# A change to a kernel

A Trainium2 kernel in raw Bass. Each change is traced through the code before it is run; then its result is given, and at the end why.

## The inputs

From the reference program:

~~~python
D_MODEL = 1024
BATCH = 1
SEQ = 256
DEPTH = 1
DEC_BATCH = 1
DEC_SEQ = 512
PAST_LEN = 128
D_REC = 512
N_REC_HEADS = 8
REC_HEAD = D_REC // N_REC_HEADS
CONV_W = 4
CONV_LEFT = 2
LRU_C = 8.0
D_SGU = 512
N_SGU_HEADS = 8
SGU_HEAD = D_SGU // N_SGU_HEADS
CHUNK = 128
D_MIX = D_REC + D_SGU
D_IN = 2 * D_REC + 2 * D_SGU
N_GROUPS = 4
N_EXP_PER_GROUP = 4
N_EXPERTS = N_GROUPS * N_EXP_PER_GROUP
TOP_K = 2
D_EXPERT = 512
D_PLE = 256
EPS = 1e-6
kernel_name = "hymba_style_rglru_sgu_hiermoe_encoder"
~~~

The reference program's inputs, by name, type and shape:

~~~text
x_prompt: float32 [1, 256, 1024]
x_sample: float32 [1, 512, 1024]
p_prompt: float32 [1, 1, 256, 256]
p_sample: float32 [1, 1, 512, 256]
g_mix: float32 [1, 1024]
w_in: float32 [1, 1024, 2048]
conv_w: float32 [1, 4, 512]
conv_b: float32 [1, 512]
lru_w_a: float32 [1, 2, 8, 64, 64]
lru_b_a: float32 [1, 2, 512]
lru_w_x: float32 [1, 2, 8, 64, 64]
lru_b_x: float32 [1, 2, 512]
lru_lambda: float32 [1, 2, 512]
sgu_ln_g: float32 [1, 512]
sgu_ln_b: float32 [1, 512]
sgu_w_s: float32 [1, 8, 128, 128]
sgu_b_s: float32 [1, 8, 128]
g_rec_out: float32 [1, 512]
g_sgu_out: float32 [1, 512]
w_out: float32 [1, 1024, 1024]
g_ffn: float32 [1, 1024]
w_router_group: float32 [1, 1024, 4]
b_router_group: float32 [1, 4]
w_router_expert: float32 [1, 1024, 16]
b_router_expert: float32 [1, 16]
w_exp_gate: float32 [1, 16, 1024, 512]
w_exp_up: float32 [1, 16, 1024, 512]
w_exp_down: float32 [1, 16, 512, 1024]
g_ple: float32 [1, 1024]
w_ple_gate: float32 [1, 1024, 1024]
w_ple_proj: float32 [1, 256, 1024]
g_final: float32 [1024]
~~~

## The kernel

This version passes the check below. Parts that the changes do not touch are left out, as marked.

~~~python
from contextlib import ExitStack
# ... lines 2 to 7 stand in the diff
ACT = mybir.ActivationFunctionType
AX = mybir.AxisListType
P = 128
D = 1024
KD = D // P
NPROMPT, NSAMPLE = 256, 512
NTOK = NPROMPT + NSAMPLE
NT = NTOK // P
SEGS = [(0, NPROMPT), (NPROMPT, NSAMPLE)]
DR = 512
C4 = DR // P
NH = 8
HD = DR // NH
NG, NEG = 4, 4
NE = NG * NEG
# ... lines 23 to 28 left out
MAX_OVER = 2 * NTOK // CAP
# ... lines 30 to 34 left out
CONV_W, CONV_B, B_A, B_X, LAM, G_REC, G_SGU, B_S = 0, 16, 20, 28, 36, 44, 48, 52
NPAR = 60
def hybrid_encoder_kernel(nc, x_prompt, x_sample, p_prompt, p_sample, g_mix, w_in, conv_w, conv_b, lru_w_a,
                          lru_b_a, lru_w_x, lru_b_x, lru_lambda, sgu_ln_g, sgu_ln_b, sgu_w_s, sgu_b_s,
                          g_rec_out, g_sgu_out, w_out, g_ffn, w_router_group, b_router_group,
                          w_router_expert, b_router_expert, w_exp_gate, w_exp_up, w_exp_down, g_ple,
                          w_ple_gate, w_ple_proj, g_final, y_prompt, y_sample):
    n2_dram = nc.dram_tensor("n2_scratch", (NTOK, D), F32, kind="Internal").ap()
    y_dram = nc.dram_tensor("y_scratch", (NSLOT, D), F32, kind="Internal").ap()
    def token_rows(prompt, sample, i):
        src, at = (prompt, i) if i < 2 else (sample, i - 2)
        return src[at * P:(at + 1) * P, :]
    with ExitStack() as ctx:
        def sb(name, shape, dt=F32):
# ... lines 49 to 60 stand in the diff
        early = ring[:, 5, :]
        wbd = early[:, 0:2048]
        w_s = early[:, 2048:3072].rearrange("p (h s) -> p h s", h=NH)
# ... lines 64 to 70 stand in the diff
        gr = regN[:, 0:C4 * NTOK].rearrange("p (c t) -> p c t", c=C4)
        TR, TI, A0, TT, HF = (regR[:, j * NTOK:(j + 1) * NTOK] for j in range(5))
        xc = regX[:, :].rearrange("p (c t) -> p c t", c=C4)
        ident = sb("ident", [P, P])
        zeros = sb("zeros", [P, 512])
        ones = sb("ones", [P, 2])
        gB = sb("gB", [P, D])
        par_rows = regR[0:NPAR, 0:P]
        chan = sb("chan", [P, NPAR])
        wr = sb("wr", [P, KD, NG + NE])
        br = sb("br", [P, NG + NE])
        tri = sb("tri", [P, P], BF16)
        onesb = sb("onesb", [P, P], BF16)
        tokid = sb("tokid", [P, NT, 2], BF16)
        iota = sb("iota", [P, CAP])
        iota16 = sb("iota16", [P, NE])
        iota4 = sb("iota4", [P, 4])
        small = sb("small", [P, 400])
        rankm = sb("rankm", [P, NE + 2, NT])
        table = sb("table", [P, 64], I32)
        slots = sb("slots", [P, 2, NT], I32)
        idsi = sb("idsi", [P, 2, 2], I32)
        idsf = sb("idsf", [P, 2, 2])
# ... lines 94 to 97 left out
        def tiny(n):
            at = taken[0]
# ... lines 100 to 105 left out
        at = 0
# ... lines 107 to 120 left out
        gF = regR[:, 2048:2048 + D]
        pp_sb = [ring[:, 0, n * 512:(n + 1) * 512] if n < 8 else ring[:, 3, (n - 4) * 512:(n - 3) * 512] for n in range(2 * NT)]
        silu = regR[:, 0:F4 * CAP].rearrange("p (f s) -> p f s", f=F4)
        hid = regR[:, F4 * CAP:2 * F4 * CAP].rearrange("p (f s) -> p f s", f=F4)
        bank = [ctx.enter_context(nc.psum_tensor(f"bank{b}", [P, 512], F32)) for b in range(8)]
        x_in = [sem(f"x_in{i}") for i in range(NT)]
        ring_in = [sem(f"ring_in{s}") for s in range(6)]
# ... lines 128 to 130 left out
        filled = sem("filled")
# ... lines 132 to 140 left out
        us_sq, us_rstd, us_scaled = sem("us_sq"), sem("us_rstd"), sem("us_scaled")
        rec_y, rec_sq, rec_g = sem("rec_y"), sem("rec_sq"), sem("rec_g")
# ... lines 143 to 148 stand in the diff
        last_over = sem("last_over")
        onehot_ready, ids_full, ids_ready = sem("onehot_ready"), sem("ids_full"), sem("ids_ready")
# ... lines 151 to 158 left out
        p_in = sem("p_in")
        moe_added = sem("moe_added")
# ... lines 161 to 167 stand in the diff
        fillers = [[f"v{2 * j + a}" for a in range(2)] for j in range(3)]
        fillers += [[f"u{2 * j + a}" for a in range(2)] for j in range(3)]
        fillers += [[f"mix{hh}" for hh in range(NH)], [f"gr{c}{s}" for c in range(C4) for s in range(2)]]
# ... lines 171 to 183 stand in the diff
                groups += [(f"n2T{i - 1}{j}", "act" if j else "dve") for j in range(2)]
            if i >= 2:
                groups += [(f"route{i - 2}", "dve")]
        groups += [("rank", "dve")]
        number = {name: n for n, (name, _) in enumerate(groups)}
        drain_count, seen = {}, {"act": 0, "dve": 0}
        for name, who in groups:
            seen[who] += 1
            drain_count[name] = seen[who]
        NGROUP = len(groups)
# ... lines 194 to 201 left out
        for n, (name, who) in enumerate(late):
# ... lines 203 to 207 left out
        def ps(name):
            return bank[number[name] % 8]
        def wait_full(eng, name):
            eng.wait_ge(filled, number[name] + 1)
        def wait_drained(eng, name):
            eng.wait_ge(act_drained if drainer[name] == "act" else dve_drained, drain_count[name])
        def wait_bank(pe, name):
            n = number[name]
            if n >= 8 and not NGROUP <= n < NGROUP + 8:
                wait_drained(pe, allgroups[n - 8][0])
        class Chain:
            def __init__(self, eng, s):
                self.eng, self.sem, self.n = eng, s, 0
            def link(self, ins):
                self.n += 1
                ins.then_inc(self.sem, 1)
                self.eng.wait_ge(self.sem, self.n)
        ssum, rstd = tiny(6 * 3), tiny(6 * 3)
        fsum, frstd = tiny(6), tiny(6)
        bn, mv, lvar, lrstd = tiny(6 * NT), tiny(2 * NT), tiny(NT), tiny(NT)
        usum, urstd, rsum, rrstd = tiny(NT), tiny(NT), tiny(NT), tiny(NT)
        hb = tiny(16)
        nlam, lab, lexp, lden, ls, ls2, lpoly, sp = (tiny(8) for _ in range(8))
# ... lines 231 to 234 left out
        def tiny(n):
            at = taken[0] - first
            taken[0] += n
            assert at + n <= 5 * NTOK - 2900
            return regR[:, 2900 + at:2900 + at + n]
        logit = tiny(NT * 20).rearrange("p (i n) -> p i n", i=NT)
        gmax, gidx, gsum, gtop = tiny(NT), tiny(NT), tiny(NT), tiny(NT)
        gsh, gexp, gone = (tiny(NT * 4).rearrange("p (i n) -> p i n", i=NT) for _ in range(3))
        el, el2, one1, one2, cand = (tiny(NT * 4).rearrange("p (i n) -> p i n", i=NT) for _ in range(5))
        e16 = tiny(NT * NE).rearrange("p (i g e) -> p i g e", i=NT, g=NG)
        m1, m2, i1, i2, xe, den = (tiny(NT) for _ in range(6))
        work = [regR[:, j * 160:j * 160 + NT * NE] for j in range(10)]
        oh1, oh2, chose, prefix, rank, slotm, lt = (w.rearrange("p (i e) -> p i e", i=NT) for w in work[:7])
        pick = work[7].rearrange("p (i e) -> p i e", i=NT)
        choseb = sb("choseb", [P, NT * NE], BF16)
        nexp, over, incl, excl, base = (tiny(NE) for _ in range(5))
        oq = regR[:, 1600:1600 + 4 * NE].rearrange("p (q e) -> p q e", q=4)
        ojn = regR[:, 1700:1700 + MAX_OVER * NE].rearrange("p (j e) -> p j e", j=MAX_OVER)
        oj2 = regR[:, 1900:1900 + MAX_OVER * NE].rearrange("p (j e) -> p j e", j=MAX_OVER)
        jexp, jfirst, jcnt = (tiny(MAX_OVER) for _ in range(3))
        T_NUM, T_EXP, T_COUNT = 0, 1, 16
        def yg(n):
            b = n % NYG
# ... lines 258 to 263 stand in the diff
            for i in range(NT):
                sp.dma_start(h[:, i, :], token_rows(x_prompt, x_sample, i)).then_inc(x_in[i], 16)
                if i == 0:
                    sp.dma_start(gB[:], g_mix[0].partition_broadcast(P)).then_inc(gB_in, 16)
            def load_in(s, col):
                sp.dma_start(slot3(s), w_in[:, col:col + DR].rearrange("(k p) n -> p k n", p=P)).then_inc(ring_in[s], 16)
            rows = lambda w, pat, **kw: w.rearrange(pat, **kw)
            for at_row, src in ((CONV_W, rows(conv_w, "k (c p) -> (k c) p", p=P)), (CONV_B, rows(conv_b, "o (c p) -> (o c) p", p=P)),
                                (B_A, rows(lru_b_a, "d (c p) -> (d c) p", p=P)), (B_X, rows(lru_b_x, "d (c p) -> (d c) p", p=P)),
                                (LAM, rows(lru_lambda, "d (c p) -> (d c) p", p=P)), (G_REC, rows(g_rec_out, "o (c p) -> (o c) p", p=P)),
                                (G_SGU, rows(g_sgu_out, "o (c p) -> (o c) p", p=P)), (B_S, sgu_b_s)):
                sp.dma_start(par_rows[at_row:at_row + src.shape[0], :], src).then_inc(par_in, 16)
            load_in(0, 0)
            sp.wait_ge(consts, 1)
            for g, src in enumerate((lru_w_a, lru_w_x)):
                for d in range(2):
                    for half in range(2):
                        lo = half * HD
# ... lines 282 to 299 stand in the diff
            for j in range(2):
                cols = slice(j * 512, (j + 1) * 512)
                sp.dma_start(more_rows[0:whole * P, cols].rearrange("(a p) d -> p a d", p=P),
                             zeros[:, :].unsqueeze(1).to_broadcast([P, whole, 512])).then_inc(zeroed, 16)
                sp.dma_start(more_rows[whole * P:, cols], zeros[0:MAX_OVER * CAP - whole * P, :]).then_inc(zeroed, 16)
            sp.wait_ge(v_ready, NT)
# ... lines 306 to 311 stand in the diff
                w = src[bass.ds(e, 1), :, :].rearrange("a r n -> (a r) n")
                dst = ring[:, s, :].rearrange("p (k n) -> p k n", k=F4) if src is w_exp_down else slot3(s)
                sp.dma_start(dst, w.rearrange("(k p) n -> p k n", p=P)).then_inc(ring_in[s], 16)
            def load_expert(par, e, waits):
# ... lines 316 to 325 stand in the diff
                    gu, down = [(gu_full, 2 * done)], [(yhi_full, done), (thi_full, done)]
                    load_expert(par, 2 * i + par, (gu, gu, down))
            sp.wait_ge(routed, 1)
            more = sp.value_load(table[0:1, T_NUM:T_NUM + 1], min_val=0, max_val=MAX_OVER)
            with sp.If(more > 0):
                with sp.Fori(0, more) as j:
                    e = sp.value_load(table[0:1, bass.ds(j + T_EXP, 1)], min_val=0, max_val=NE - 1)
                    gu, down = [(gu_full, 2 * (NE + j))], [(yhi_full, NE + j), (thi_full, NE + j)]
                    load_expert(0, e, (gu, gu, down))
# ... lines 335 to 338 left out
            for a, s in enumerate((1, 2)):
                sp.dma_start(slot3(s), w_ple_gate[:, a * 512:(a + 1) * 512].rearrange("(k p) n -> p k n", p=P)).then_inc(ring_in[s], 16)
            sp.wait_ge(yhi_full, NE - 1)
            sp.wait_ge(thi_full, NE - 1)
            sp.dma_start(ring[:, 3, 0:2 * D].rearrange("p (k n) -> p k n", k=2),
                         w_ple_proj.rearrange("(k p) n -> p k n", p=P)).then_inc(ring_in[3], 16)
            for i in range(NT):
                sp.wait_ge(fin_norm, i + 1)
                sp.dma_start(token_rows(y_prompt, y_sample, i), ntok[:, i, :]).then_inc(stored, 16)
            sp.wait_ge(stored, 16 * NT)
        @block.gpsimd
        def _(pool):
# ... lines 351 to 359 left out
            nc.gpsimd.memset(ones[:], 1.0).then_inc(consts, 1)
# ... lines 361 to 377 left out
            def rstd_of(src, dst, n, scale, out_sem):
                ch.link(nc.gpsimd.tensor_scalar(src, src, scale, EPS, ALU.mult, ALU.add))
                nc.gpsimd.tensor_tensor(dst, src, nhalf[:, 0:n], ALU.pow).then_inc(out_sem, 1)
            def norm_rstd(k, tiles=range(NT)):
                for i in tiles:
                    pool.wait_ge(sumsq_done, k * NT + i + 1)
# ... lines 384 to 395 stand in the diff
            pool.wait_ge(n2_stored, 16 * NT)
            def gather(r, par, ids_at):
# ... lines 398 to 430 left out
            for i in range(NT + 1):
                if NT - NYG // 2 + 1 <= i + 2 < NT:
                    norm_rstd(2, [i + 2])
                if i >= 1:
                    pool.wait_ge(fin_sumsq, i)
                    rstd_of(fsum[:, i - 1:i], frstd[:, i - 1:i], 1, 1.0 / D, fin_rstd)
        @block.tensor
        def _(pe):
            pe.wait_ge(consts, 16)
            def transposes(name, parts):
                wait_bank(pe, name)
                at = 0
                for src, n in parts:
                    q = nc.tensor.transpose(ps(name)[:src.shape[1], at:at + n], src, ident[0:n, 0:n])
                    at += n
                q.then_inc(filled, 1)
            def product(name, out, pairs):
                wait_bank(pe, name)
# ... lines 449 to 454 stand in the diff
                    for j in range(2):
                        transposes(f"{prefix}{i}{j}", [(ntok[:, i, (4 * j + a) * P:(4 * j + a + 1) * P], P) for a in range(4)])
            norm_transposes("nT", 0)
            pe.wait_ge(par_in, 16 * 8)
            transposes("par", [(par_rows[:, :], NPAR)])
# ... lines 460 to 478 stand in the diff
                        pe.wait_ge(v_ready, NT)
                        wait_drained(pe, "wsT1")
# ... lines 481 to 490 stand in the diff
                if unit == 0:
                    pe.wait_ge(wbd_in, 16 * 8)
                for g in range(2):
                    w = wbd[:, ((d * 2 + g) * C4 + c) * P:((d * 2 + g) * C4 + c + 1) * P]
                    for s, (t0, n) in enumerate(SEGS):
                        name = f"gate{unit}{g}{s}"
                        product(name, ps(name)[:, 0:n], [(w, xc[:, c, t0:t0 + n])])
                for name in fillers[unit]:
                    filler(name)
            for c in range(C4):
                for s, tiles in enumerate(((0, 1, 2, 3), (4, 5))):
                    if c == 0:
# ... lines 503 to 533 stand in the diff
                        for s, tiles in enumerate(((0, 1, 2, 3), (4, 5))):
                            transposes(f"pT{k}{s}", [(p_tm[:, t, k * P:(k + 1) * P], P) for t in tiles])
                if 1 <= i <= NT:
                    norm_transposes("n2T", 1, [i - 1])
                if i >= 2:
# ... lines 539 to 545 stand in the diff
                out = ps("rank")[:, i * NE:(i + 1) * NE]
                parts = [(onesb, t) for t in range(i)] + ([(tri, i)] if i < NT else [])
                for n, (w, t) in enumerate(parts):
                    q = nc.tensor.matmul(out, w[:], choseb[:, t * NE:(t + 1) * NE], start=(n == 0), stop=(n == len(parts) - 1))
            q.then_inc(filled, 1)
            wait_drained(pe, "rank")
            wait_drained(pe, f"n2T{NT - 1}1")
            def ids(at):
                pe.wait_ge(onehot_ready, at + 1)
                if not (isinstance(at, int) and at == 0):
                    pe.wait_ge(ids_ready, 2 * at)
# ... lines 557 to 561 left out
            def turn(part, par, t_at):
# ... lines 563 to 565 left out
                for a in range(4 if part < 2 else KD):
# ... lines 567 to 572 left out
            def hidden(f, par, n):
                sg, su, _ = moe_slots(par)
# ... lines 575 to 595 left out
            def one_round(r, par, loads, prev_hidden, turn_next):
# ... lines 597 to 599 left out
                pe.wait_ge(ring_in[sg], loads[0])
                pe.wait_ge(ring_in[su], loads[1])
# ... lines 602 to 616 left out
                pe.wait_ge(ring_in[sd], loads[2])
# ... lines 618 to 670 left out
            pe.wait_ge(ring_in[3], 16 * (1 + NE // 2 + more + 1))
# ... lines 672 to 677 left out
            for sl in (1, 2):
                pe.wait_ge(ring_in[sl], 16 * (1 + NE // 2 + more + 1))
            for i in range(NT + 1):
# ... lines 681 to 684 left out
                if i >= 1:
                    for j in range(2):
                        wait_drained(pe, f"n3T{i - 1}{j}")
                    for j in range(2):
                        name = f"pg{i - 1}{j}"
                        product(name, ps(name)[:, :], [(nT[:, k, (i - 1) * P:i * P], slot3((1, 2)[j])[:, k, :]) for k in range(KD)])
        @block.scalar
        def _(act):
# ... lines 693 to 696 left out
            def drain(name, out, func=ACT.Identity, view=None, **kw):
                wait_full(act, name)
                nc.scalar.activation(out, ps(name)[:, 0:out.free_size()] if view is None else view, func, **kw).then_inc(act_drained, 1)
            def drain_norm(prefix, tiles=range(NT)):
                for i in tiles:
                    name = f"{prefix}{i}1"
# ... lines 703 to 716 stand in the diff
                elif name[0] == "u":
                    drain(name, u_tm[:, int(name[1]), :], ACT.Gelu_apprx_tanh)
                elif name[:2] == "gr":
                    t0, n = SEGS[int(name[3])]
                    wait_full(act, "mix7")
                    drain(name, gr[:, int(name[2]), t0:t0 + n], ACT.Gelu_apprx_tanh)
            for unit in range(8):
                c, d = unit // 2, unit % 2
                col = d * C4 + c
                if unit == 0:
                    act.wait_ge(decay_ready, 1)
                else:
                    act.wait_ge(scan_part, 2 * unit)
                    if unit >= 2:
                        act.wait_ge(rec_sum, unit // 2)
                for g, dst in enumerate((TR, TI)):
                    for s, (t0, n) in enumerate(SEGS):
                        drain(f"gate{unit}{g}{s}", dst[:, t0:t0 + n], ACT.Tanh, scale=0.5, bias=hb[:, g * 8 + col:g * 8 + col + 1])
                act.wait_ge(act_drained, drain_count[f"gate{unit}01"])
                nc.scalar.activation(A0, TR, ACT.Exp, scale=c4[:, col:col + 1], bias=c4[:, col:col + 1]).then_inc(rec_exp, 1)
                nc.scalar.activation(TT, TR, ACT.Tanh, scale=c2[:, col:col + 1], bias=c2[:, col:col + 1]).then_inc(rec_exp, 1)
# ... lines 738 to 743 stand in the diff
                    fill(name)
                if unit < 7:
                    root()
                if unit == 6:
                    for i in range(NT):
# ... lines 749 to 759 stand in the diff
                    sumsq(i, ssum[:, NT + i:NT + i + 1], dve_drained, drain_count[f"out{i}1r"])
                if i == NT:
                    for k in range(2):
                        drain(f"pT{k}1", pT[:, k, 512:768])
# ... lines 764 to 770 stand in the diff
            nc.scalar.activation(xe, m2, ACT.Exp).then_inc(route_exp, 1)
            def turned(part, par, t_at):
                act.wait_ge(t_full, 3 * t_at + part + 1)
                if part < 2:
                    nc.scalar.activation(moe["xT", par][:, 4 * part:4 * part + 4, 0:P],
                                         bank[4][:, :].rearrange("p (k s) -> p k s", k=4), ACT.Copy).then_inc(t_drained, 1)
                else:
                    nc.scalar.activation(moe["xT", par][:, :, P:CAP],
                                         bank[4][:, 0:KD * CAP2].rearrange("p (k s) -> p k s", k=KD), ACT.Copy).then_inc(t_drained, 1)
# ... lines 780 to 785 left out
            def y_out(r, par, first, store_count):
# ... lines 787 to 789 left out
                nc.scalar.activation(moe["y", par][:, 512:D], bank[7][:, :], ACT.Copy).then_inc(yhi_drained, 1)
                act.wait_ge(thi_full, r + 1)
                nc.scalar.activation(moe["y2", par][:, 512:D], bank[5][0:CAP2, :], ACT.Copy).then_inc(yhi_drained, 1)
# ... lines 793 to 819 left out
            def take_embed(i):
                for j in range(2):
                    drain(f"pp{i}{j}", pp_sb[2 * i + j])
# ... lines 823 to 827 left out
            for i in range(-2, NT + 1):
                if 0 <= i < NT:
                    drain_norm("n3T", [i])
# ... lines 831 to 834 left out
                if i < 1:
                    continue
                for j in range(2):
# ... lines 838 to 842 left out
                    nc.scalar.activation(sig[:, n % 2, :], ps(name)[:, :], ACT.Sigmoid).then_inc(act_drained, 1)
                sumsq(i - 1, fsum[:, i - 1:i], h_ready, 2 * i, fin_sumsq)
        @block.vector
        def _(dve):
# ... lines 847 to 849 left out
            def drain(name, make):
                wait_full(dve, name)
                make(ps(name)).then_inc(dve_drained, 1)
            def normalise(k, i, gain_loads, src, scale):
                dve.wait_ge(rstd_done, k * NT + i + 1)
                dve.wait_ge(gB_in, 16 * gain_loads)
                V.scalar_tensor_tensor(out=ntok[:, i, :], in0=h[:, i, :], scalar=scale[:, src:src + 1], in1=gB[:],
                                       op0=ALU.mult, op1=ALU.mult).then_inc(norm_done, 1)
# ... lines 858 to 868 stand in the diff
            V.tensor_tensor(lab, chan[:, LAM:LAM + 8], nlam, ALU.max).then_inc(halves_ready, 1)
            link(V.tensor_scalar(hb, chan[:, B_A:B_A + 16], 0.5, None, ALU.mult))
            for c in range(C4):
# ... lines 872 to 885 left out
                for s, (t0, n) in enumerate(SEGS):
                    name = f"xr{c}{s}"
                    wait_full(dve, name)
                    x = ps(name)
                    tap = lambda k: chan[:, CONV_W + k * C4 + c:CONV_W + k * C4 + c + 1]
# ... lines 891 to 896 left out
            def fill(name):
# ... lines 898 to 908 left out
                elif name[:3] == "mix":
                    hh = int(name[3])
                    if hh == 0:
                        dve.wait_ge(act_drained, drain_count["u5"])
                    uu = u_tm[:, :, hh * HD:(hh + 1) * HD]
                    drain(name, lambda b: V.scalar_tensor_tensor(out=uu, in0=b[:, 0:NT * HD].rearrange("p (i c) -> p i c", i=NT),
                                                                 scalar=chan[:, B_S + hh:B_S + hh + 1], in1=uu, op0=ALU.add, op1=ALU.mult))
            for unit in range(8):
                c, d = unit // 2, unit % 2
                dve.wait_ge(act_drained, drain_count[f"gate{unit}11"])
                link(V.scalar_tensor_tensor(out=TI, in0=TI, scalar=1.0, in1=xc[:, c, :], op0=ALU.add, op1=ALU.mult))
                dve.wait_ge(rec_exp, 2 * (unit + 1))
# ... lines 921 to 923 left out
                for name in fillers[unit]:
                    fill(name)
                dve.wait_ge(rec_mult, unit + 1)
                link(V.tensor_tensor(TI, TI, TR, ALU.mult))
                for s, (t0, n) in enumerate(SEGS):
                    if d == 0:
                        q = V.tensor_tensor_scan(HF[:, t0:t0 + n], A0[:, t0:t0 + n], TI[:, t0:t0 + n], 0.0, ALU.mult, ALU.add)
                    else:
                        rev = slice(t0 + n - 1, t0 - 1 if t0 else None, -1)
                        q = V.tensor_tensor_scan(TT[:, rev], A0[:, rev], TI[:, rev], 0.0, ALU.mult, ALU.add)
                    q.then_inc(scan_part, 1)
                dve.wait_ge(scan_part, 2 * (unit + 1))
                if d == 1:
                    V.tensor_tensor(xc[:, c, :], HF, TT, ALU.add).then_inc(rec_sum, 1)
                if unit == 6:
                    dve.wait_ge(us_rstd, 1)
# ... lines 940 to 954 stand in the diff
                if g == "r":
                    drain(name, lambda b: V.scalar_tensor_tensor(out=hs, in0=b[:, :], scalar=rrstd[:, i:i + 1], in1=hs, op0=ALU.mult, op1=ALU.add))
# ... lines 957 to 984 stand in the diff
            idx4 = iota[:, 0:4].unsqueeze(1).to_broadcast([P, NT, 4])
            idxm = iota4[:, :].unsqueeze(1).to_broadcast([P, NT, 4])
# ... lines 987 to 993 left out
            first_max(logit[:, :, 0:NG], gmax, gidx, gone)
            link(V.tensor_tensor(gsh, logit[:, :, 0:NG], b3(gmax), ALU.subtract))
            link(V.tensor_tensor(e16, logit[:, :, NG:].rearrange("p i (g e) -> p i g e", g=NG),
                                 gone.unsqueeze(3).to_broadcast([P, NT, NG, NEG]), ALU.mult))
# ... lines 998 to 1001 left out
            V.tensor_tensor(m2, m2, m1, ALU.subtract).then_inc(route_max, 1)
            dve.wait_ge(route_max, 1)
            for oh, one in ((oh1, one1), (oh2, one2)):
                o4 = oh.rearrange("p i (g e) -> p i g e", g=NG)
                link(V.tensor_copy(o4, gone.unsqueeze(3).to_broadcast([P, NT, NG, NEG])))
# ... lines 1007 to 1013 left out
            def make_onehot(at, e, ramp):
                if not (isinstance(at, int) and at == 0):
                    dve.wait_ge(ids_full, at)
# ... lines 1017 to 1019 left out
            def take_ids(at, par, gathered_before):
                dve.wait_ge(ids_full, at + 1)
# ... lines 1022 to 1025 left out
                dve.wait_ge(ids_sum, 2 * at + 2)
# ... lines 1027 to 1030 left out
            V.tensor_copy(nexp, ps("rank")[:, NT * NE:(NT + 1) * NE]).then_inc(dve_drained, 1)
# ... lines 1032 to 1123 left out
            for i in range(-2, NT + 1):
                if 0 <= i < NT:
                    drain_norm("n3T", [i])
# ... lines 1127 to 1170 left out
        args.append(nc.dram_tensor(name, (n, D), F32, kind="ExternalOutput").ap())
# ... lines 1172 to 1174 left out
~~~

## The check

Each version is built for the chip and then run in the instruction-level simulator with its race detector on. The run must end, and the outputs must be finite and agree with the reference within bounds. A version can fail by a data race, a semaphore race, a deadlock, NaN or inf, wrong values, a read of memory that it has not written, or a refusal by the build. The simulator fills memory that was never written with NaN and refuses most reads of bytes that still belong to an earlier tile.

## Change 1, to the kernel above

~~~diff
--- before.py
+++ after.py
@@ -2,6 +2,7 @@
 import concourse.bass as bass
 from concourse import mybir
 F32 = mybir.dt.float32
+F32R = mybir.dt.float32r
 BF16 = mybir.dt.bfloat16
 I32 = mybir.dt.int32
 ALU = mybir.AluOpType
@@ -49,12 +50,18 @@
             return ctx.enter_context(nc.sbuf_tensor(name, shape, dt))
         def sem(name):
             return ctx.enter_context(nc.semaphore(name))
-        ring = sb("ring", [P, 6, 4096])
-        h = sb("h", [P, NT, D])
-        regT = sb("regT", [P, KD * NTOK])
-        regN = sb("regN", [P, NT * D])
-        regR = sb("regR", [P, 5 * NTOK])
-        regX = sb("regX", [P, C4 * NTOK])
+        big_at = [(nc.sbuf_usable_end - 4 * (6 * 4096 + 3 * NT * D + 5 * NTOK + C4 * NTOK)) // 32 * 32]
+        def region(name, shape):
+            at = big_at[0]
+            big_at[0] += 4 * shape[1] * (shape[2] if len(shape) > 2 else 1)
+            return (nc.alloc_sbuf_tensor_at(name, shape, F32, offset=at),
+                    nc.alloc_sbuf_tensor_at(name + "_r", shape, F32R, offset=at))
+        ring, ringR = region("ring", [P, 6, 4096])
+        h, hR = region("h", [P, NT, D])
+        regT, regTR = region("regT", [P, KD * NTOK])
+        regN, _ = region("regN", [P, NT * D])
+        regR, _ = region("regR", [P, 5 * NTOK])
+        regX, regXR = region("regX", [P, C4 * NTOK])
         wsT = sb("wsT", [P, NH, P])
         def slot3(s):
             return ring[:, s, :].rearrange("p (k n) -> p k n", k=KD)
@@ -64,7 +71,14 @@
         ln_g = early[:, 3072:3584]
         ln_b = early[:, 3584:4096]
         nT = regT[:, :].rearrange("p (k t) -> p k t", k=KD)
-        ysT = ring[:, 1, 0:C4 * NTOK].rearrange("p (c t) -> p c t", c=C4)
+        nT_hi = regTR[:, :].rearrange("p (i k t) -> p k i t", i=NT, k=KD)
+        nT_lo = hR[:, :, :].rearrange("p i (k t) -> p k i t", k=KD)
+        ys_hi = regTR[:, 0:C4 * NTOK].rearrange("p (c t) -> p c t", c=C4)
+        ys_lo = regTR[:, C4 * NTOK:2 * C4 * NTOK].rearrange("p (c t) -> p c t", c=C4)
+        xc_hi = ringR[:, 2, 0:C4 * NTOK].rearrange("p (c t) -> p c t", c=C4)
+        xc_lo = regXR[:, :].rearrange("p (c t) -> p c t", c=C4)
+        SPLIT = {"xr": (0, 1), "v": (2, 3), "u": (4, 0), "gr": (1, 2), "wo0": (3, 4), "wo1": (0, 1)}
+        n2T_buf = regR[:, 0:2 * D].rearrange("p (b k t) -> p b k t", b=2, k=KD)
         ntok = regN[:, :].rearrange("p (i d) -> p i d", i=NT)
         v_tm = regN[:, 0:NT * DR].rearrange("p (i d) -> p i d", i=NT)
         u_tm = regN[:, NT * DR:2 * NT * DR].rearrange("p (i d) -> p i d", i=NT)
@@ -143,6 +157,9 @@
         rr_rstd = sem("rr_rstd")
         h_ready = sem("h_ready")
         n2_stored = sem("n2_stored")
+        hi_ready = {u: sem(f"hi_ready_{u}") for u in SPLIT}
+        lo_ready = {u: sem(f"lo_ready_{u}") for u in SPLIT}
+        nT_high, ys_high, rec_high = sem("nT_high"), sem("ys_high"), sem("rec_high")
         route_max, route_exp, chosen, routed = sem("route_max"), sem("route_exp"), sem("chosen"), sem("routed")
         ids_sum, ramp_ready = sem("ids_sum"), sem("ramp_ready")
         turn_go, gather_go = sem("turn_go"), sem("gather_go")
@@ -161,7 +178,7 @@
         gF_in, pgm_done = sem("gF_in"), sem("pgm_done")
         fin_sumsq, fin_rstd, fin_norm = sem("fin_sumsq"), sem("fin_rstd"), sem("fin_norm")
         stored = sem("stored")
-        groups = [(f"nT{i}{j}", "act" if j else "dve") for i in range(NT) for j in range(2)]
+        groups = [(f"nT{i}{j}", "dve") for i in range(NT) for j in range(2)]
         groups += [("par", "dve")]
         groups += [(f"xr{c}{s}", "dve") for c in range(C4) for s in range(2)]
         groups += [(f"wsT{j}", "act") for j in range(2)]
@@ -171,13 +188,14 @@
         for unit in range(8):
             groups += [(f"gate{unit}{g}{s}", "act") for g in range(2) for s in range(2)]
             groups += [(x, "dve" if x[:3] == "mix" else "act") for x in fillers[unit]]
-        groups += [(f"ysT{c}{s}", "act" if s else "dve") for c in range(C4) for s in range(2)]
-        groups += [(f"out{i}{j}s", "dve") for i in range(2) for j in range(2)]
-        groups += [("ssq", "dve")]
+        groups += [(f"ysT{c}{s}", "dve") for c in range(C4) for s in range(2)]
+        first_half = [("s", i) for i in range(4)] + [("ssq", 0)] + [("r", i) for i in range(4)]
+        first_half += [(g, i) for i in range(4, NT) for g in "sr"]
+        groups += [("ssq" if g == "ssq" else f"out{i}0{g}", "dve") for g, i in first_half]
         pT_groups = [(f"pT{k}{s}", "act" if s else "dve") for k in range(2) for s in range(2)]
         for i in range(NT + 2):
             if i < NT:
-                groups += [(f"out{i}{j}{g}", "dve") for j in range(2) for g in ("r" if i < 2 else "sr")]
+                groups += [(f"out{i}1{g}", "dve") for g in "sr"]
             if i == NT:
                 groups += pT_groups
             if 1 <= i <= NT:
@@ -258,6 +276,21 @@
             return ring[:, 4 + b // 4, (b % 4) * D:(b % 4 + 1) * D]
         def moe_slots(par):
             return (1, 2, 3) if par == 0 else (4, 5, 0)
+        QW = 1024
+        def split_high(act, unit):
+            lo, hi = SPLIT[unit]
+            act.wait_ge(ring_in[lo], 32 if unit == "wo1" else 16)
+            for q in range(4):
+                c = slice(q * QW, (q + 1) * QW)
+                nc.scalar.activation(ringR[:, hi, c], ring[:, lo, c], ACT.Copy).then_inc(hi_ready[unit], 1)
+        def split_low(eng, engine, unit):
+            lo, hi = SPLIT[unit]
+            for q in range(4):
+                c = slice(q * QW, (q + 1) * QW)
+                eng.wait_ge(hi_ready[unit], q + 1)
+                engine.tensor_tensor(ringR[:, lo, c], ring[:, lo, c], ringR[:, hi, c].bitcast(F32), ALU.subtract).then_inc(lo_ready[unit], 1)
+        def both_parts(unit):
+            return tuple(ringR[:, s, :].rearrange("p (k n) -> p k n", k=KD) for s in reversed(SPLIT[unit]))
         block = ctx.enter_context(nc.Block())
         @block.sync
         def _(sp):
@@ -282,18 +315,16 @@
                         dst = wbd[lo:lo + HD, (d * 2 + g) * C4 * P:(d * 2 + g + 1) * C4 * P].rearrange("i (c j) -> i c j", c=C4)[:, :, lo:lo + HD]
                         sp.dma_start(dst, src[d].rearrange("(c s) i j -> s i c j", s=2)[half]).then_inc(wbd_in, 16)
             sp.dma_start(w_s, sgu_w_s.rearrange("h t s -> t h s")).then_inc(ws_in, 16)
-            load_in(1, 3 * DR)
+            load_in(2, 3 * DR)
             sp.dma_start(ln_g, sgu_ln_g[0].partition_broadcast(P)).then_inc(ln_in, 16)
             sp.dma_start(ln_b, sgu_ln_b[0].partition_broadcast(P)).then_inc(ln_in, 16)
-            load_in(2, 2 * DR)
-            load_in(3, DR)
+            load_in(4, 2 * DR)
             sp.dma_start(wr[:, :, 0:NG], w_router_group.rearrange("(k p) n -> p k n", p=P)).then_inc(wr_in, 16)
             sp.dma_start(wr[:, :, NG:], w_router_expert.rearrange("(k p) n -> p k n", p=P)).then_inc(wr_in, 16)
             sp.dma_start(br[:, 0:NG], b_router_group[0].partition_broadcast(P)).then_inc(wr_in, 16)
             sp.dma_start(br[:, NG:], b_router_expert[0].partition_broadcast(P)).then_inc(wr_in, 16)
-            sp.dma_start(slot3(4), w_out[:, 0:512].rearrange("(k p) n -> p k n", p=P)).then_inc(ring_in[4], 16)
             wait_full(sp, f"xr{C4 - 1}1")
-            sp.dma_start(slot3(0), w_out[:, 512:1024].rearrange("(k p) n -> p k n", p=P)).then_inc(ring_in[0], 16)
+            load_in(1, DR)
             sp.wait_ge(consts, 16)
             more_rows = y_dram[NE * CAP:, :]
             whole = MAX_OVER * CAP // P
@@ -306,6 +337,12 @@
             wait_drained(sp, "wsT1")
             for i in range(NT):
                 sp.dma_start(p_tm[:, i, :], token_rows(p_prompt, p_sample, i)).then_inc(p_in, 16)
+            for j, (s, last) in enumerate(((3, "v5"), (0, "u5"))):
+                wait_full(sp, last)
+                sp.dma_start(slot3(s), w_out[:, j * 512:(j + 1) * 512].rearrange("(k p) n -> p k n", p=P)).then_inc(ring_in[s], 16)
+            wait_full(sp, f"gr{C4 - 1}1")
+            for i in range(NT):
+                sp.dma_start(h[:, i, :], token_rows(x_prompt, x_sample, i)).then_inc(x_in[i], 16)
             def load_weights(s, src, e, waits):
                 for sm, value in waits:
                     sp.wait_ge(sm, value)
@@ -316,10 +353,12 @@
                 for s, src, wait in zip(moe_slots(par), (w_exp_gate, w_exp_up, w_exp_down), waits):
                     load_weights(s, src, e, wait)
             full = lambda name: (filled, number[name] + 1)
-            load_weights(2, w_exp_up, 0, [full("u5")])
-            load_weights(3, w_exp_down, 0, [full("gr31")])
+            load_weights(3, w_exp_down, 0, [full(f"out{NT - 1}0r")])
+            load_weights(4, w_exp_gate, 1, [])
             load_weights(1, w_exp_gate, 0, [full(f"out{NT - 1}1r")])
-            load_expert(1, 1, ([], [full("pT11")], []))
+            load_weights(2, w_exp_up, 0, [])
+            load_weights(5, w_exp_up, 1, [full("pT11")])
+            load_weights(0, w_exp_down, 1, [])
             with sp.Fori(1, NE // 2) as i:
                 for par in range(2):
                     done = 2 * i + par - 1
@@ -384,12 +423,16 @@
                     a = k * NT + i
                     rstd_of(ssum[:, a:a + 1], rstd[:, a:a + 1], 1, 1.0 / D, rstd_done)
             norm_rstd(0)
+            split_low(pool, nc.gpsimd, "v")
+            split_low(pool, nc.gpsimd, "u")
             for i in range(NT):
                 pool.wait_ge(ln_var, i + 1)
                 ch.link(nc.gpsimd.tensor_scalar(lvar[:, i:i + 1], mv[:, 2 * i + 1:2 * i + 2], 1.0, EPS, ALU.mult, ALU.add))
                 nc.gpsimd.tensor_tensor(lrstd[:, i:i + 1], lvar[:, i:i + 1], nhalf[:, 0:1], ALU.pow).then_inc(ln_rstd, 1)
+            split_low(pool, nc.gpsimd, "gr")
             pool.wait_ge(us_sq, NT)
             rstd_of(usum, urstd, NT, 1.0 / DR, us_rstd)
+            split_low(pool, nc.gpsimd, "wo0")
             wait_drained(pool, "ssq")
             rstd_of(rsum, rrstd, NT, 1.0 / DR, rr_rstd)
             norm_rstd(1)
@@ -449,6 +492,16 @@
                 for k, (a, b) in enumerate(pairs):
                     q = nc.tensor.matmul(out, a, b, start=(k == 0), stop=(k == len(pairs) - 1))
                 q.then_inc(filled, 1)
+            def product3(name, out, terms):
+                wait_bank(pe, name)
+                passes = [(a[i], b[j]) for a, b in terms for i, j in ((0, 0), (0, 1), (1, 0))]
+                for n, (a, b) in enumerate(passes):
+                    q = nc.tensor.matmul(out, a, b, start=(n == 0), stop=(n == len(passes) - 1))
+                q.then_inc(filled, 1)
+            def n_cols(k, i0, n):
+                return nT_hi[:, k, i0:i0 + n, :], nT_lo[:, k, i0:i0 + n, :]
+            def n_tile(k, i):
+                return nT_hi[:, k, i, :], nT_lo[:, k, i, :]
             def norm_transposes(prefix, k, tiles=range(NT)):
                 for i in tiles:
                     pe.wait_ge(norm_done, k * NT + i + 1)
@@ -460,19 +513,23 @@
             for i in range(NT):
                 for j in range(2):
                     wait_drained(pe, f"nT{i}{j}")
-            pe.wait_ge(ring_in[0], 16)
+            pe.wait_ge(lo_ready["xr"], 4)
+            def channel_major(unit, c, s):
+                t0, n = SEGS[s]
+                name = f"{unit}{c}{s}"
+                w = both_parts(unit)
+                product3(name, ps(name)[:, 0:n], [([x[:, k, c * P:(c + 1) * P] for x in w], n_cols(k, t0 // P, n // P)) for k in range(KD)])
             for c in range(C4):
-                for s, (t0, n) in enumerate(SEGS):
-                    name = f"xr{c}{s}"
-                    product(name, ps(name)[:, 0:n], [(slot3(0)[:, k, c * P:(c + 1) * P], nT[:, k, t0:t0 + n]) for k in range(KD)])
+                for s in range(2):
+                    channel_major("xr", c, s)
             pe.wait_ge(ws_in, 16)
             for j in range(2):
                 transposes(f"wsT{j}", [(w_s[:, 4 * j + a, :], P) for a in range(4)])
             def filler(name):
                 if name[0] in "vu":
-                    i, s = int(name[1]), 1 if name[0] == "v" else 2
-                    pe.wait_ge(ring_in[s], 16)
-                    product(name, ps(name)[:, :], [(nT[:, k, i * P:(i + 1) * P], slot3(s)[:, k, :]) for k in range(KD)])
+                    i, w = int(name[1]), both_parts(name[0])
+                    pe.wait_ge(lo_ready[name[0]], 4)
+                    product3(name, ps(name)[:, :], [(n_tile(k, i), [x[:, k, :] for x in w]) for k in range(KD)])
                 elif name[:3] == "mix":
                     hh = int(name[3])
                     if hh == 0:
@@ -481,10 +538,8 @@
                     product(name, ps(name)[:, 0:NT * HD].rearrange("p (i c) -> p i c", i=NT),
                             [(wsT[:, hh, :], v_tm[:, :, hh * HD:(hh + 1) * HD])])
                 else:
-                    c, s = int(name[2]), int(name[3])
-                    t0, n = SEGS[s]
-                    pe.wait_ge(ring_in[3], 16)
-                    product(name, ps(name)[:, 0:n], [(slot3(3)[:, k, c * P:(c + 1) * P], nT[:, k, t0:t0 + n]) for k in range(KD)])
+                    pe.wait_ge(lo_ready["gr"], 4)
+                    channel_major("gr", int(name[2]), int(name[3]))
             for unit in range(8):
                 c, d = unit // 2, unit % 2
                 wait_drained(pe, f"xr{c}1")
@@ -503,31 +558,32 @@
                         pe.wait_ge(us_scaled, tiles[-1] + 1)
                     transposes(f"ysT{c}{s}", [(u_tm[:, i, c * P:(c + 1) * P], P) for i in tiles])
             def out_product(i, j, g):
-                w, src, row = slot3((4, 0)[j]), (xc if g == "r" else ysT), (0 if g == "r" else C4)
+                w = both_parts(f"wo{j}")
+                src, row = ((xc_hi, xc_lo), 0) if g == "r" else ((ys_hi, ys_lo), C4)
                 name = f"out{i}{j}{g}"
-                product(name, ps(name)[:, :], [(src[:, c, i * P:(i + 1) * P], w[:, row + c, :]) for c in range(C4)])
+                product3(name, ps(name)[:, :], [([x[:, c, i * P:(i + 1) * P] for x in src], [x[:, row + c, :] for x in w]) for c in range(C4)])
             for c in range(C4):
                 for s in range(2):
                     wait_drained(pe, f"ysT{c}{s}")
-            pe.wait_ge(ring_in[4], 16)
-            pe.wait_ge(ring_in[0], 32)
-            for i in range(2):
-                for j in range(2):
-                    out_product(i, j, "s")
-            pe.wait_ge(rec_sq, C4)
-            wait_bank(pe, "ssq")
-            for i in range(NT):
-                for c in range(C4):
-                    q = nc.tensor.matmul(ps("ssq")[:, i:i + 1], gr[:, c, i * P:(i + 1) * P], ones[:, 0:1],
-                                         start=(c == 0), stop=(c == C4 - 1))
-            q.then_inc(filled, 1)
-            pe.wait_ge(rec_g, C4)
+            pe.wait_ge(lo_ready["wo0"], 4)
+            for g, i in first_half:
+                if g != "ssq":
+                    out_product(i, 0, g)
+                    continue
+                pe.wait_ge(rec_sq, C4)
+                wait_bank(pe, "ssq")
+                for t in range(NT):
+                    for c in range(C4):
+                        q = nc.tensor.matmul(ps("ssq")[:, t:t + 1], gr[:, c, t * P:(t + 1) * P], ones[:, 0:1],
+                                             start=(c == 0), stop=(c == C4 - 1))
+                q.then_inc(filled, 1)
+                pe.wait_ge(rec_g, C4)
+            pe.wait_ge(lo_ready["wo1"], 4)
             pe.wait_ge(wr_in, 16 * 4)
             for i in range(NT + 2):
                 if i < NT:
-                    for j in range(2):
-                        for g in ("r" if i < 2 else "sr"):
-                            out_product(i, j, g)
+                    for g in "sr":
+                        out_product(i, 1, g)
                 if i == NT:
                     pe.wait_ge(p_in, 16 * NT)
                     for k in range(2):
@@ -539,7 +595,7 @@
                     for j in range(2):
                         wait_drained(pe, f"n2T{i - 2}{j}")
                     name = f"route{i - 2}"
-                    product(name, ps(name)[:, 0:NG + NE], [(nT[:, k, (i - 2) * P:(i - 1) * P], wr[:, k, :]) for k in range(KD)])
+                    product(name, ps(name)[:, 0:NG + NE], [(n2T_buf[:, i % 2, k, :], wr[:, k, :]) for k in range(KD)])
             pe.wait_ge(chosen, 1)
             wait_bank(pe, "rank")
             for i in range(NT + 1):
@@ -703,14 +759,22 @@
                     drain(name, nT[:, 4:8, i * P:(i + 1) * P], view=ps(name)[:, :].rearrange("p (k t) -> p k t", k=4))
             for i in range(NT):
                 sumsq(i, ssum[:, i:i + 1], x_in[i], 16)
-            drain_norm("nT")
+            for i in range(NT):
+                for j in range(2):
+                    name = f"nT{i}{j}"
+                    wait_full(act, name)
+                    nc.scalar.activation(nT_hi[:, 4 * j:4 * j + 4, i, :], ps(name)[:, :].rearrange("p (k t) -> p k t", k=4),
+                                         ACT.Copy).then_inc(nT_high, 1)
+            split_high(act, "xr")
             act.wait_ge(halves_ready, 1)
             nc.scalar.activation(lexp, lab, ACT.Exp, scale=-1.0).then_inc(exp_lam, 1)
             act.wait_ge(norm_done, NT)
             act.dma_start(gB[:], g_ffn[0].partition_broadcast(P)).then_inc(gB_in, 16)
+            split_high(act, "v")
             for j in range(2):
                 name = f"wsT{j}"
                 drain(name, wsT[:, 4 * j:4 * j + 4, :], view=ps(name)[:, :].rearrange("p (h t) -> p h t", h=4))
+            split_high(act, "u")
             def fill(name):
                 if name[0] == "v":
                     drain(name, v_tm[:, int(name[1]), :], ACT.Gelu_apprx_tanh)
@@ -738,6 +802,8 @@
                 def root():
                     act.wait_ge(rec_m2, unit + 1)
                     nc.scalar.activation(TR, TR, ACT.Sqrt, scale=0.25).then_inc(rec_mult, 1)
+                if unit == 3:
+                    split_high(act, "gr")
                 if unit == 7:
                     root()
                 for name in fillers[unit]:
@@ -749,11 +815,19 @@
                         act.wait_ge(dve_drained, drain_count["mix7"])
                         nc.scalar.activation(v_tm[:, i, :], u_tm[:, i, :], ACT.Square, accum_out=usum[:, i:i + 1]).then_inc(us_sq, 1)
                         act.wait_ge(us_sq, i + 1)
+                    split_high(act, "wo0")
             for c in range(C4):
-                drain(f"ysT{c}1", ysT[:, c, 512:768], scale=chan[:, G_SGU + c:G_SGU + c + 1])
+                for s, (t0, n) in enumerate(((0, 512), (512, 256))):
+                    name = f"ysT{c}{s}"
+                    wait_full(act, name)
+                    nc.scalar.activation(ys_hi[:, c, t0:t0 + n], ps(name)[:, 0:n], ACT.Copy,
+                                         scale=chan[:, G_SGU + c:G_SGU + c + 1]).then_inc(ys_high, 1)
             for c in range(C4):
                 act.wait_ge(rec_y, c + 1)
                 nc.scalar.activation(gr[:, c, :], xc[:, c, :], ACT.Square).then_inc(rec_sq, 1)
+            for c in range(C4):
+                nc.scalar.activation(xc_hi[:, c, :], xc[:, c, :], ACT.Copy, scale=chan[:, G_REC + c:G_REC + c + 1]).then_inc(rec_high, 1)
+            split_high(act, "wo1")
             wait_full(act, "ssq")
             for i in range(NT + 1):
                 if i < NT:
@@ -764,7 +838,8 @@
                 if i >= 1:
                     act.wait_ge(norm_done, NT + i)
                     act.dma_start(n2_dram[(i - 1) * P:i * P, :], ntok[:, i - 1, :]).then_inc(n2_stored, 16)
-                    drain_norm("n2T", [i - 1])
+                    name = f"n2T{i - 1}1"
+                    drain(name, n2T_buf[:, (i - 1) % 2, 4:8, :], view=ps(name)[:, :].rearrange("p (k t) -> p k t", k=4))
             act.dma_start(gB[:], g_ple[0].partition_broadcast(P)).then_inc(gB_in, 16)
             act.wait_ge(route_max, 1)
             nc.scalar.activation(gexp, gsh, ACT.Exp).then_inc(route_exp, 1)
@@ -858,11 +933,17 @@
             def drain_norm(prefix, tiles=range(NT)):
                 for i in tiles:
                     drain(f"{prefix}{i}0", lambda b, i=i: V.tensor_copy(nT[:, 0:4, i * P:(i + 1) * P], b[:, :].rearrange("p (k t) -> p k t", k=4)))
+            def low_nT(i):
+                for j in range(2):
+                    dve.wait_ge(nT_high, 2 * i + j + 1)
+                    drain(f"nT{i}{j}", lambda b: V.tensor_tensor(nT_lo[:, 4 * j:4 * j + 4, i, :], b[:, :].rearrange("p (k t) -> p k t", k=4),
+                                                                 nT_hi[:, 4 * j:4 * j + 4, i, :].bitcast(F32), ALU.subtract))
             for i in range(NT):
                 normalise(0, i, 1, i, rstd)
                 if i:
-                    drain_norm("nT", [i - 1])
-            drain_norm("nT", [NT - 1])
+                    low_nT(i - 1)
+            low_nT(NT - 1)
+            split_low(dve, V, "xr")
             drain("par", lambda b: V.tensor_copy(chan[:, :], b[:, 0:NPAR]))
             dve.wait_ge(dve_drained, drain_count["par"])
             link(V.tensor_scalar(nlam, chan[:, LAM:LAM + 8], -1.0, None, ALU.mult))
@@ -940,15 +1021,18 @@
                     for i in range(NT):
                         V.tensor_scalar(u_tm[:, i, :], u_tm[:, i, :], urstd[:, i:i + 1], None, ALU.mult).then_inc(us_scaled, 1)
             for c in range(C4):
-                drain(f"ysT{c}0", lambda b, c=c: V.tensor_scalar(ysT[:, c, 0:512], b[:, :], chan[:, G_SGU + c:G_SGU + c + 1], None, ALU.mult))
+                for s, (t0, n) in enumerate(((0, 512), (512, 256))):
+                    dve.wait_ge(ys_high, 2 * c + s + 1)
+                    drain(f"ysT{c}{s}", lambda b: V.scalar_tensor_tensor(out=ys_lo[:, c, t0:t0 + n], in0=b[:, 0:n], scalar=chan[:, G_SGU + c:G_SGU + c + 1],
+                                                                         in1=ys_hi[:, c, t0:t0 + n].bitcast(F32), op0=ALU.mult, op1=ALU.subtract))
             for c in range(C4):
                 dve.wait_ge(rec_sum, c + 1)
                 dve.wait_ge(act_drained, drain_count[f"gr{c}1"])
                 V.tensor_tensor(xc[:, c, :], xc[:, c, :], gr[:, c, :], ALU.mult).then_inc(rec_y, 1)
             for c in range(C4):
-                dve.wait_ge(rec_sq, c + 1)
-                dve.wait_ge(rec_y, c + 1)
-                V.tensor_scalar(xc[:, c, :], xc[:, c, :], chan[:, G_REC + c:G_REC + c + 1], None, ALU.mult).then_inc(rec_g, 1)
+                dve.wait_ge(rec_high, c + 1)
+                V.scalar_tensor_tensor(out=xc_lo[:, c, :], in0=xc[:, c, :], scalar=chan[:, G_REC + c:G_REC + c + 1],
+                                       in1=xc_hi[:, c, :].bitcast(F32), op0=ALU.mult, op1=ALU.subtract).then_inc(rec_g, 1)
             def add_out(i, j, g):
                 hs = h[:, i, j * 512:(j + 1) * 512]
                 name = f"out{i}{j}{g}"
@@ -957,28 +1041,34 @@
                 else:
                     drain(name, lambda b: V.tensor_tensor(hs, b[:, :], hs, ALU.add))
                 dve.wait_ge(dve_drained, drain_count[name])
-            for i in range(2):
-                for j in range(2):
-                    add_out(i, j, "s")
-            drain("ssq", lambda b: V.tensor_copy(rsum, b[:, 0:NT]))
-            dve.wait_ge(rr_rstd, 1)
+            for n, (g, i) in enumerate(first_half):
+                if g == "ssq":
+                    drain("ssq", lambda b: V.tensor_copy(rsum, b[:, 0:NT]))
+                    dve.wait_ge(rr_rstd, 1)
+                    continue
+                if n < 4 or i >= 4:
+                    dve.wait_ge(x_in[i], 32)
+                add_out(i, 0, g)
+                if n == 8:
+                    split_low(dve, V, "wo1")
             dve.wait_ge(wr_in, 64)
+            def take_n2T(i):
+                drain(f"n2T{i}0", lambda b: V.tensor_copy(n2T_buf[:, i % 2, 0:4, :], b[:, :].rearrange("p (k t) -> p k t", k=4)))
             def take_logits(i):
                 drain(f"route{i}", lambda b: V.tensor_tensor(logit[:, i, :], b[:, 0:NG + NE], br[:, :], ALU.add))
             for i in range(NT):
-                for j in range(2):
-                    for g in ("r" if i < 2 else "sr"):
-                        add_out(i, j, g)
-                    if j == 0 and i >= 1:
-                        normalise(1, i - 1, 2, NT + i - 1, rstd)
+                add_out(i, 1, "s")
                 if i >= 1:
-                    drain_norm("n2T", [i - 1])
+                    normalise(1, i - 1, 2, NT + i - 1, rstd)
+                add_out(i, 1, "r")
+                if i >= 1:
+                    take_n2T(i - 1)
                 if i >= 2:
                     take_logits(i - 2)
             for k in range(2):
                 drain(f"pT{k}0", lambda b, k=k: V.tensor_copy(pT[:, k, 0:512], b[:, :]))
             normalise(1, NT - 1, 2, 2 * NT - 1, rstd)
-            drain_norm("n2T", [NT - 1])
+            take_n2T(NT - 1)
             take_logits(NT - 2)
             take_logits(NT - 1)
             b3 = lambda a: a.unsqueeze(2).to_broadcast([P, NT, 4])
~~~

### Trace

1. Hunks in order.
- `F32R` added.
- `region()` places `ring`, `h`, `regT`, `regN`, `regR`, `regX` by offset, each with an F32 and an F32R handle on the same bytes.
- Views: `nT_hi`, `ys_hi`, `ys_lo` (regT), `nT_lo` (h), `xc_hi` (slot 2), `xc_lo` (regX), `n2T_buf` (regR[0:2048]), `SPLIT`.
- Semaphores `hi_ready`, `lo_ready`, `nT_high`, `ys_high`, `rec_high`.
- Groups: `nT`, `ysT` drained by dve; `out` order by `first_half`.
- `split_high`, `split_low`, `both_parts`.
- SP: loads to slots 2, 4, 1, 3, 0; `h` reloaded; expert loads reordered.
- Pool: `split_low` v, u, gr, wo0.
- PE: `product3`, new waits, routing from `n2T_buf`.
- ACT: high parts. DVE: low parts, `add_out` order.

2. Space. The region is 4·(24576+18432+3840+3072) = 199680 bytes. The printed remaining tiles: wsT 4096, gB 4096, zeros 2048, wr 640, small 1600, ident 512, tri and onesb 512, chan 240, rankm 432, table 256, choseb 192, and small ones. Tile sizes are unchanged; CAP and lines 94 to 97 are left out, so the total cannot be formed.

3. `nT_lo` over `h`. `low_nT(i-1)` writes h[i-1] after `normalise(0,i)` is issued. It waits `nT_high` ≥ 2(i-1)+j+1, which follows `filled` for `nT{i-1}{j}`, which follows `norm_done` ≥ i. So normalise's read of h[i-1] is complete, and sumsq's read precedes it through `rstd_done`. ACT reads the bank first and DVE only after `nT_high`: no two-engine bank overlap. PE reuses bank n after `dve_drained`, which follows both reads.

4. Unit xr, lo 0, hi 1. `split_high` waits `ring_in[0]` ≥ 16 and writes slot 1 in four quarters; DVE waits `hi_ready` q+1; PE waits `lo_ready["xr"]` 4. `load_in(1, DR)` waits `xr31` full, so slot 1's readers on PE are done, and DVE's reads of slot 1 precede them. `par` is group 12, bank 4, waiting on drain of `nT20`: reachable before `split_low`.

5. Unit v, lo 2, hi 3. Slot 3 is untouched before. Wait `ring_in[2]` ≥ 16, one load. Pool's `split_low` follows; the fillers wait `lo_ready["v"]` 4. Closed by that wait.

6. Unit u, lo 4, hi 0. Slot 0 holds xr's low part, read by PE through `xr31`. Does ACT's write to slot 0 follow? `split_high(act,"u")` stands after `drain("wsT1")`, whose `wait_full` needs `filled` past `wsT1`, numbered after `xr31`. The Trainium skill, page PSUM, states that matmuls complete in program order, so the count covers `xr31`.

7. Unit gr, lo 1, hi 2. `split_high` waits `ring_in[1]` ≥ 16; slot 1 now gets its first DMA from `load_in(1, DR)`, so 16 is unambiguous. Slot 2 holds v low, last read by `v5` in unit 2; ACT at unit 3 has passed `wait_full` for `v5` and `gate3..`. Pool reaches `split_low gr` after the `ln_var` loop; needed in unit 7 only.

8. Unit wo0, lo 3, hi 4. SP loads slot 3 after `v5` full with `then_inc(ring_in[3], 16)`; no earlier load of slot 3 remains, so wait 16 matches. Slot 4 (u low) is last read by `u5`, drained by ACT at unit 5, before unit 6. Pool waits `us_sq` first, then splits; no cycle.

9. Unit wo1, lo 0, hi 1. Load after `u5` full brings `ring_in[0]` to 32, the wait used. Slot 1 (gr low) last read by `gr31`; ACT has drained it in unit 7. DVE splits at n == 8; PE waits `lo_ready["wo1"]` only after all thirteen `first_half` groups, whose bank waits reach back eight groups, to n ≤ 4. Free of a cycle.

10. Ring counts for the experts. Slots 1, 2, 3 each had one load before expert 0, and still have one: matches `16 * (1 + NE // 2 + more + 1)`. Slot 4: one (w_out, now u). Slot 0: two, as before. Slot 5 unchanged. Overwrites: slots 3, 4 after `out50r` full, the last wo0 reader; slots 1, 2, 0 after `out51r`, the last reader of wo1 and `xc_hi`. DVE's read of `xc_hi` precedes via `rec_g`. SP's waits stand in rising order, and the empty wait lists sit behind them.

11. `h` reload waits `gr31` full, the last reader of `nT_lo`. `x_in[i]` reaches 32; the first 16 was consumed long before. `add_out` waits 32 for n = 0..3 and i = 4, 5; n = 5..8 follow. ACT's `sumsq` waits `out{i}1r` drained, the last add to h[i].

12. `ys_hi`/`ys_lo` over `nT_hi`. ACT writes after `ysT00` full, later than `gr31` on PE. DVE waits `ys_high` 2c+s+1, from 1 to 8. `ACT.Copy` is given `scale=chan[:, ...]`, a pointer; the passing line used `Identity`. The Trainium skill, page ScalarE activation tables, says id 128 (Copy) gets its own operand handling, without naming a refusal of a pointer scale. A build risk stays open.

13. `xc_hi` and `xc_lo`. ACT: squares wait `rec_y` c+1, then the copies read xc[c] with `rec_y` 4 already seen. Slot 2 (gr high) was last read by `gr31`. DVE writes `xc_lo[c]` in place over xc[c] after `rec_high` c+1 only; the waits on `rec_sq` and `rec_y` are removed. Is the Square read of xc[c] finished? The Square precedes the copy on ACT, and the Trainium skill, page PSUM, states ScalarE queues are strict FIFO; the increment of the later copy therefore stands behind it. The DVE read after its own write is covered through `rec_y` → ACT → `rec_high`. Whether the detector credits `rec_high` with the earlier Square is the thinnest ordering here.

14. `n2T_buf` in regR[0:2048], over TR, TI, A0. First writes follow `n2T0j` full, after the recurrence: `rec_sum` 4 → `rec_y` → `rec_g` → PE. Tile i goes to i % 2; `route{i-2}` reads i % 2 = (i-2) % 2. Reuse: tile 2 is written after `n2T2j` full (trip 3); `route0` ran on trip 2. Tile 5 (trip 6) after `route3` (trip 5). `logit` begins at 2900; `work` is written after `take_logits(5)`.

15. Drain order on DVE must match `groups`. Trip i: `out{i}1s`, `out{i}1r`, `n2T{i-1}0`, `route{i-2}`; trip 6: `pT`, `n2T50`, `route4`; then `route5`. Identical. `normalise(1,i-1)` needs only `out{i-1}1r`, already drained. ACT lost its `nT` and `ysT` drains with the groups. The removed `wait` set on PE (`ring_in` 0–4) is replaced by `lo_ready`.

16. Operands. `product3` pairs F32R with F32R: hi·hi, hi·lo, lo·hi, 24 or 12 matmuls, one `start`. Moving `n_cols` is [128, 4, 128] with step 1024: 512 columns, against a flat output `[:, 0:n]`. Pool writes F32R in SBUF, no PSUM. `low_nT` and `ys_lo` take one PSUM input. All F32R matmul operands are written through F32R handles; DMAs keep F32, so no cast. Reads of slot `lo` by F32 handle follow the F32 DMA. `h`, `nT`, ring later return to F32 names by full writes. The dropped lo·lo term is second order.

17. Weighing. No count disagrees and no cycle was found. Possible faults, by order met: a build refusal (pointer scale on `Copy`, F32R outputs, the fixed-offset region), then the in-place `xc_lo` write against the Square read, the riskiest new access, closed by `dve.wait_ge(rec_high, c + 1)` with ACT's FIFO order. None is certain, so the forecast is a pass.

Verdict before the run: it passes the check (chance of passing: 57 in 100).

### Result

The version passed the check.

## Why change 1 passed

A near version read memory that it had not written, or went out of bounds:

~~~text
RuntimeError: Attempt to read data for sbuf tensor regT_53 (id: 10) accessed memory that's potentially conflicting with
  - regT_r_54 (line 58, 
~~~

From that version to this one:

~~~diff
--- before.py
+++ after.py
@@ -78,7 +78,4 @@
         xc_hi = ringR[:, 2, 0:C4 * NTOK].rearrange("p (c t) -> p c t", c=C4)
         xc_lo = regXR[:, :].rearrange("p (c t) -> p c t", c=C4)
-        xc_hi_f = ring[:, 2, 0:C4 * NTOK].rearrange("p (c t) -> p c t", c=C4)
-        ys_hi_f = regT[:, 0:C4 * NTOK].rearrange("p (c t) -> p c t", c=C4)
-        nT_hi_f = regT[:, :].rearrange("p (i k t) -> p k i t", i=NT, k=KD)
         SPLIT = {"xr": (0, 1), "v": (2, 3), "u": (4, 0), "gr": (1, 2), "wo0": (3, 4), "wo1": (0, 1)}
         n2T_buf = regR[:, 0:2 * D].rearrange("p (b k t) -> p b k t", b=2, k=KD)
@@ -292,5 +289,5 @@
                 c = slice(q * QW, (q + 1) * QW)
                 eng.wait_ge(hi_ready[unit], q + 1)
-                engine.tensor_tensor(ringR[:, lo, c], ring[:, lo, c], ring[:, hi, c], ALU.subtract).then_inc(lo_ready[unit], 1)
+                engine.tensor_tensor(ringR[:, lo, c], ring[:, lo, c], ringR[:, hi, c].bitcast(F32), ALU.subtract).then_inc(lo_ready[unit], 1)
         def both_parts(unit):
             return tuple(ringR[:, s, :].rearrange("p (k n) -> p k n", k=KD) for s in reversed(SPLIT[unit]))
@@ -941,5 +938,5 @@
                     dve.wait_ge(nT_high, 2 * i + j + 1)
                     drain(f"nT{i}{j}", lambda b: V.tensor_tensor(nT_lo[:, 4 * j:4 * j + 4, i, :], b[:, :].rearrange("p (k t) -> p k t", k=4),
-                                                                 nT_hi_f[:, 4 * j:4 * j + 4, i, :], ALU.subtract))
+                                                                 nT_hi[:, 4 * j:4 * j + 4, i, :].bitcast(F32), ALU.subtract))
             for i in range(NT):
                 normalise(0, i, 1, i, rstd)
@@ -1028,5 +1025,5 @@
                     dve.wait_ge(ys_high, 2 * c + s + 1)
                     drain(f"ysT{c}{s}", lambda b: V.scalar_tensor_tensor(out=ys_lo[:, c, t0:t0 + n], in0=b[:, 0:n], scalar=chan[:, G_SGU + c:G_SGU + c + 1],
-                                                                         in1=ys_hi_f[:, c, t0:t0 + n], op0=ALU.mult, op1=ALU.subtract))
+                                                                         in1=ys_hi[:, c, t0:t0 + n].bitcast(F32), op0=ALU.mult, op1=ALU.subtract))
             for c in range(C4):
                 dve.wait_ge(rec_sum, c + 1)
@@ -1036,5 +1033,5 @@
                 dve.wait_ge(rec_high, c + 1)
                 V.scalar_tensor_tensor(out=xc_lo[:, c, :], in0=xc[:, c, :], scalar=chan[:, G_REC + c:G_REC + c + 1],
-                                       in1=xc_hi_f[:, c, :], op0=ALU.mult, op1=ALU.subtract).then_inc(rec_g, 1)
+                                       in1=xc_hi[:, c, :].bitcast(F32), op0=ALU.mult, op1=ALU.subtract).then_inc(rec_g, 1)
             def add_out(i, j, g):
                 hs = h[:, i, j * 512:(j + 1) * 512]
~~~

`region()` lays two tensors over the same bytes, for example `regT` and `regT_r`. The rule comes from the message and from the check above: most reads under one name are refused while the bytes belong to the other name. The easiest place to break is the subtraction that forms each low part. ACT writes the high part through the F32R handle (`nT_hi`, `ys_hi`, `xc_hi`, `ringR[:, hi, c]`), and DVE or Pool needs it as fp32.

The near version read it through `nT_hi_f = regT[:, :]...`. The message names `regT_53` against `regT_r_54`. The read is likely the one in `low_nT`, which DVE issues before its `ys_hi_f` read of the same tensor. `dve.wait_ge(nT_high, 2 * i + j + 1)` stands in both versions, so ordering was not the fault. This version reads `nT_hi[:, 4 * j:4 * j + 4, i, :].bitcast(F32)`, keeping the writer's name. `ys_hi`, `xc_hi` and `ringR[:, hi, c]` get the same fix; their old forms were likely to fail alike (not run).

The other input, `ring[:, lo, c]`, is read under the name its DMA wrote. In the earlier kernel each buffer had one name. Both handles share one offset, so a chip would likely read the same bytes (not run); the simulator pass says nothing about F32R rounding on a chip.

The trace in hindsight. Step 16 came closest, checking names for matmul operands and slot `lo`, but it never named the `.bitcast(F32)` reads that decide the case, and step 17 ranked the in-place `xc_lo` write as riskiest.

Step 9 counts correctly: the bank waits of the `first_half` groups reach back to n ≤ 4, since `first_half` has 4+1+4+4 = 13 groups. Step 16 gives the shape of `n_cols` for the 512-token segment only; for the 256-token segment it is [128, 2, 128], 256 columns.

The result settles, for the build and the simulator, the space of step 2, the pointer scale on `Copy` in step 12, and the detector's acceptance of `rec_high` in step 13. Steps 2, 7, 10 and 16 rested partly on left-out lines; step 16's "full writes" was a guess.

To carry over. When a change places two tensors of different dtype at one SBUF offset, check for each read that it uses the name under which the bytes were last written; to read bytes written through an F32R handle as fp32, `bitcast` the writer's handle.
